# A change to a kernel

A Trainium2 kernel in raw Bass. Each change is traced through the code before it is run; then its result is given, and at the end why.

## The inputs

From the reference program:

~~~python
D_MODEL = 1024
BATCH = 1
SEQ = 512
DEPTH = 2
SSM_GROUP = 16
N_GROUPS = D_MODEL // SSM_GROUP
SSM_STATE = 64
DT_MIN = 1e-3
DT_MAX = 1e-1
N_HEADS = 8
QK_NOPE = 128
QK_ROPE = 64
V_HEAD = 128
Q_LORA = 384
KV_LORA = 256
ROPE_THETA = 10000.0
Q_BLOCK = 128
SM_SCALE = (QK_NOPE + QK_ROPE) ** -0.5
NEG_INF = -1e30
D_FF = 4 * D_MODEL
N_A_LAYERS = DEPTH // 2
N_B_LAYERS = DEPTH - N_A_LAYERS
DN_ALPHA = (2 * DEPTH) ** 0.25
DN_BETA = (8 * DEPTH) ** -0.25
LN_EPS = 1e-5
RMS_EPS = 1e-6
CHUNK = 64
N_KV_HEADS = 2
HEAD_DIM = 64
ATTN_WIDTH = N_HEADS * HEAD_DIM
ROPE_DIM = HEAD_DIM // 4
ROPE_THETA_2 = 500000.0
N_IDX_HEADS = 4
IDX_DIM = 64
TOPK_MAX = 256
SGU_CHUNK = 128
SGU_GROUPS = 8
SGU_WIDTH = D_MODEL - ATTN_WIDTH
SGU_GROUP_DIM = SGU_WIDTH // SGU_GROUPS
D_FF_2 = -(-(8 * D_MODEL) // (3 * 256)) * 256
PLE_DIM = 256
ALPHA = (2 * DEPTH) ** 0.25
BETA = (8 * DEPTH) ** -0.25
Q_COLS = N_HEADS * HEAD_DIM
KV_COLS = N_KV_HEADS * HEAD_DIM
IK_COLS = IDX_DIM
def setup_inputs(seed=0):
    out = dict(first_inputs(seed))
    for name, value in second_inputs(seed + 1).items():
        if name != "x":
            out[name + "_2"] = value
    return out
def setup_inputs(seed=0):
    import zlib
    import numpy as np
    out = dict(_drawn_inputs(seed))
    spreads = {}
    factors = {'ssm_lam_re': 64.0,
     'ssm_lam_im': 39.944,
     'ssm_log_dt': 40.568,
     'ssm_b_re': 53.68,
     'ssm_b_im': 54.608,
     'ssm_c_re': 54.0,
     'ssm_c_im': 54.256,
     'kv_norm_g': 8.0,
     'q_norm_g': 8.0,
     'sgu_b_2': 22.421,
     'sgu_ln_g_2': 90.073,
     'sgu_ln_b_2': 92.844}
    for name, (base, spread) in spreads.items():
        noise = np.random.default_rng([zlib.crc32(name.encode()), seed]).standard_normal(out[name].shape)
        drawn = base * np.exp(spread * noise) if base else spread * noise
        out[name] = __import__('jax').numpy.asarray(drawn.astype(out[name].dtype))
    for name, factor in factors.items():
        out[name] = (out[name] * factor).astype(out[name].dtype)
    return out
~~~

## The kernel

This version passes the check below. Parts that the changes do not touch are left out, as marked.

~~~python
import math
from contextlib import ExitStack
import concourse.bass as bass
from concourse import mybir
F32 = mybir.dt.float32
F32R = mybir.dt.float32r
I32 = mybir.dt.int32
BF16 = mybir.dt.bfloat16
ALU = mybir.AluOpType
ACT = mybir.ActivationFunctionType
AX = mybir.AxisListType
P = 128
D = 1024
S = 512
# ... lines 15 to 22 left out
G, GC, NS = 64, 16, 64
L = 8
NC = S // L
Q = G // 2
# ... lines 27 to 103 left out
def two_blocks(nc, w, out, last=99):
# ... lines 105 to 109 left out
    with ExitStack() as ctx:
        sems = {}
        def sem(name):
            if name not in sems:
                sems[name] = ctx.enter_context(nc.semaphore(name))
            return sems[name]
# ... lines 116 to 129 left out
        ident = at("ident", 112, [P, 240])
# ... lines 131 to 139 left out
        pw = at("pw", 116.75, [P, 2, 9, Q])
# ... lines 141 to 154 left out
        AR = 120.75
        hidh = at("hidh", AR, [P, 16, S], F32R)
        hidl = at("hidl", AR + 32, [P, 16, S], F32R)
        xc = at("xc", AR, [NC, L, D])
        xg = at("xg", 64, [NC, G, L * GC])
        yg = at("yg", AR, [NC, L, D])
        ab = at("ab", AR + 32, [P, 2, Q, L, GC])
        tm = at("tm", AR + 32, [P, L, 2, Q, GC])
        mt = [at("mt_re", AR + 64, [P, Q, P]), at("mt_im", 80, [P, Q, P])]
        ca = at("ca", 16, [P, Q, 2, L, GC])
        pa = [at("pa0", 0, [P, Q, GC]), at("pa1", 2, [P, Q, GC])]
        b_in = at("b_in", AR + 64, [P, 2, Q, GC])
        bb = at("bb", AR + 68, [P, 2, Q, GC])
        sc = at("sc", AR + 72, [P, 20, Q])
        lam = at("lam", AR + 76, [Q, 3, P])
        ldt = at("ldt", AR + 78, [Q, 2])
        cc = at("cc", AR + 80, [P, 2, Q, GC])
        cn = at("cn", 104, [P, 2, 8, 2, NS])
        kk = at("kk", 96, [P, 2, Q, GC])
        dbc = at("dbc", 100, [P, Q, 2, GC])
        uu = at("uu", 48, [P, G, NC])
        sst = at("sst", 64, [P, 2, Q, NC])
        hst = at("hst", 80, [P, 2, Q, NC])
# ... lines 178 to 182 left out
        a64t = at("a64t", AR + 85.5625, [P, 2, Q])
# ... lines 184 to 225 left out
        ps = ctx.enter_context(nc.psum_tensor("ps", [P, 8, 512], F32))
# ... lines 227 to 268 left out
        def wide(x):
            return x.unsqueeze(2).broadcast_to([P, Q, GC])
# ... lines 271 to 278 left out
        def _(sp):
# ... lines 280 to 287 left out
            sp.dma_start(xc[:], w["x"][0].rearrange("(c j) d -> c j d", j=L)).then_inc(sem("x_in"), 16)
# ... lines 289 to 310 left out
        def _(pool):
# ... lines 312 to 319 left out
            link(pool.memset(ident[:], 0.0))
# ... lines 321 to 325 left out
            link(pool.affine_select(out=ident[:], in_=ident[:], compare_op=ALU.not_equal, fill=1.0, base=0,
# ... lines 327 to 330 left out
            link(pool.tensor_copy(identb[:], ident[:, 0:P]))
# ... lines 332 to 346 left out
            for j in AB_POOL:
                ins = cmul(pool, link, ab[:, 0, :, j, :], ab[:, 1, :, j, :], wide(pw[:, 0, L - 1 - j, :]),
                           wide(pw[:, 1, L - 1 - j, :]), bb[:, 0], bb[:, 1], pa[0][:], pa[1][:])
                ins.then_inc(sem("ab_pool"), 1)
                pool.wait_ge(sem("ab_pool"), j - AB_POOL[0] + 1)
            pool.wait_ge(sem("c_rd"), 4)
            for i in range(L):
                wd = [wide(pw[:, x, i + 1, :]) for x in range(2)]
                for x, op in ((0, ALU.add), (1, ALU.subtract)):
                    pool.tensor_tensor(pa[0][:], cc[:, x], wd[0], ALU.mult)
                    link(pool.tensor_tensor(pa[1][:], cc[:, 1 - x], wd[1], ALU.mult))
                    ins = pool.tensor_tensor(ca[:, :, x, i, :], pa[0][:], pa[1][:], op)
                    if i < L - 1 or x == 0:
# ... lines 360 to 362 left out
            dm = ident[:, (L - 1) * GC:L * GC].unsqueeze(1).broadcast_to([P, Q, GC])
# ... lines 364 to 369 left out
            for a in range(2):
                pool.wait_ge(sem("kk_rd"), a + 1)
                pool.tensor_tensor(kk[:, a], kk[:, a], dbc[:, :, a, :], ALU.add).then_inc(sem("kk_ok"), 1)
# ... lines 373 to 437 left out
        def _(pe):
# ... lines 439 to 463 left out
                st["a"] += n
            def token_major(k_tiles, width, ah, al, ready=None, between=None, hidden=None, bank0=4,
                            tiles=None):
                k = 0
                while k < k_tiles:
                    s = st["g"] % 2
                    m = min(4 if width > 256 else 8, k_tiles - k)
                    if between and k + m == k_tiles:
                        between()
                    pe.wait_ge(lo_ready, st["g"] + 1)
                    if hidden:
                        pe.wait_ge(dve_l, hidden[0] + (k + m) // hidden[1])
                    def product(t, q):
                        return mm3(ps[:, bank0 + t, 0:width], ah[:, k + q, t * P:(t + 1) * P],
                                   al[:, k + q, t * P:(t + 1) * P],
                                   whi[:, s, q * width:(q + 1) * width], wlo[:, s, q * width:(q + 1) * width],
                                   k + q == 0, k + q == k_tiles - 1)
                    if ready is not None and k == 0:
                        pe.wait_ge(sem("xt_f"), ready + bank0 + TT)
                        for q in range(m):
                            pe.wait_ge(sem("xt_lo"), ready + q + 1)
                            for t in range(TT):
                                ins = product(t, q)
                        ins.then_inc(chunk_used, 1)
                        st["g"] += 1
                        k += m
                        continue
                    if ready is not None:
                        pe.wait_ge(sem("xt_lo"), ready + KD)
                    for t in range(TT):
                        if k == 0 and st["b"] > 0:
                            pe.wait_ge(b_free[t], st["b"])
                        if tiles is not None and k == 0:
                            pe.wait_ge(sem("xt_f"), tiles + bank0 + t + 1)
                        for q in range(m):
                            ins = product(t, q)
                        if k + m == k_tiles and t < TT - 1:
                            ins.then_inc(b_done, 1)
                    ins.then_inc(chunk_used, 1)
                    st["g"] += 1
                    k += m
                st["b"] += 1
            def to_channels(k):
                for t in range(TT):
                    pe.wait_ge(sem("ln_z"), TT * k + t + 1)
                    for c in range(KD // 2 if t < TT - 1 else KD):
                        for u in ([t] if c < KD // 2 else range(TT)):
                            ins = pe.transpose(ps[:, c, u * P:(u + 1) * P], res[:, u, c * P:(c + 1) * P], ident[:, 0:P])
                        if t == TT - 1:
                            ins.then_inc(sem("xt_pe"), 1)
            def turn(name, parts, banks=(0, 1, 2, 3), base=0):
                for n, piece in enumerate(parts):
                    if n >= len(banks):
                        pe.wait_ge(sem(name + "_rd"), base + n - len(banks) + 1)
                    for t in range(TT):
                        ins = pe.transpose(ps[:, banks[n % len(banks)], t * P:(t + 1) * P], piece(t), ident[:, 0:P])
                    ins.then_inc(sem(name + "_pe"), 1)
            pe.wait_ge(sem("lam_in"), 48)
            pe.wait_ge(sem("ident_ok"), 3)
            pe.wait_ge(sem("ldt_wide"), 1)
            for i in range(3):
                ins = pe.transpose(ps[:, 0, i * Q:(i + 1) * Q], lam[:, i, :], ident[0:Q, 0:Q])
            ins.then_inc(sem("lam_pe"), 1)
            pe.wait_ge(sem("c_in"), 64)
            for i in range(2):
                for n in range(8):
                    ins = pe.transpose(ps[:, 1 + 2 * i + n // 4, (n % 4) * P:(n % 4 + 1) * P],
                                       cn[:, i, n].rearrange("r d p -> r (d p)"), ident[:, 0:P])
            ins.then_inc(sem("c_pe"), 1)
            for n in range(8):
                if n >= 3:
                    pe.wait_ge(sem("u_rd"), n - 2)
                pe.wait_ge(sem("xg_ok"), n + 1)
                for gg in range(8):
                    ins = pe.transpose(ps[:, 5 + n % 3, gg * NC:(gg + 1) * NC], xg[:, 8 * n + gg, :],
                                       ident[0:NC, 0:NC])
                ins.then_inc(sem("u_pe"), 1)
            pe.wait_ge(sem("u_rd"), 8)
            pe.wait_ge(sem("ab_ok"), 1)
            pe.wait_ge(sem("ab_pool"), len(AB_POOL))
            pe.wait_ge(sem("ab_act"), 2)
            for m in range(16):
                if m >= 4:
                    pe.wait_ge(sem(f"mt_rd{m % 2}"), (m - 4) // 2 + 1)
                for qq in range(4):
                    ins = pe.transpose(ps[:, MB[m % 4], qq * P:(qq + 1) * P],
                                       ab[:, m // 8, 4 * (m % 8) + qq].rearrange("p j c -> p (j c)"), ident[:, 0:P])
                ins.then_inc(sem("mt_pe"), 1)
            for m in range(8):
                if m == 0:
                    pe.wait_ge(sem("mt_rd0"), 4)
                    pe.wait_ge(sem("mt_rd1"), 4)
                if m == 4:
                    pe.wait_ge(sem("mt_rd0"), 8)
                    pe.wait_ge(sem("mt_rd1"), 8)
                if m >= 2:
                    pe.wait_ge(sem(f"s_rd{m % 2}"), (m - 2) // 2 + 1)
                for qq in range(8):
                    q = 8 * (m % 4) + qq
                    for a in range(2):
# ... lines 564 to 583 stand in the diff
            for m in range(16):
                if m >= 2:
                    pe.wait_ge(sem("y_rd"), m - 1)
                for a in range(2):
                    for qq in range(2):
                        q = 2 * m + qq
                        o = ps[0:NC, 2 * (m % 2) + a, qq * P:(qq + 1) * P]
                        for r in range(2):
                            pe.matmul(o, hst[a * NS:(a + 1) * NS, r, q, :], ca[a * NS:(a + 1) * NS, q, r],
                                      start=r == 0, stop=False)
                        ins = pe.matmul(o, uu[:, 2 * q + a, :], tm[:, :, a, q, :], start=False, stop=True)
                ins.then_inc(sem("y_mm"), 1)
            pe.wait_ge(sem("y_rd"), 16)
            for c in range(KD):
                if c >= 4:
                    pe.wait_ge(sem("yt_lo"), c - 3)
                for j in range(L):
                    ins = pe.transpose(ps[:, c % 4, j * NC:(j + 1) * NC], yg[:, j, c * P:(c + 1) * P], ident[0:NC, 0:NC])
                ins.then_inc(sem("yt_pe"), 1)
            pe.wait_ge(sem("yt_lo"), KD)
            def relu_mlp(k):
                for half in range(2):
                    a0 = st["a"]
                    channel_major(8, KD, xh, xl, 2 if half == 0 else 0, KD * (k - 1) if half == 0 else None)
                    for n in range(2):
                        token_major(16, 512, hidh, hidl, hidden=(a0, 2))
            channel_major(KD, KD, xh, xl, 2)
            for n in range(2):
                token_major(KD, 512, hidh, hidl, hidden=(0, 1))
            to_channels(0)
            relu_mlp(1)
            to_channels(1)
            token_major(KD, KVL + ROPE, xh, xl, KD, bank0=0)
            def turn_kv():
                pe.wait_ge(sem("kv_ok"), 1)
                turn("kvl", [lambda t, c=c: ckv[:, t, c * P:(c + 1) * P] for c in range(2)] + [lambda t: krd[:, t, :]])
            token_major(KD, QL, xh, xl, between=turn_kv)
            pe.wait_ge(sem("kvl_rd"), 3)
            def keys(c):
                s = st["g"] % 2
                for h in range(4):
                    for k in range(2):
                        o = k * 1024 + h * 256
                        ins = mm3(ps[:, h, :], whi[:, s, o:o + P], wlo[:, s, o:o + P], ckvh[:, k, :], ckvl[:, k, :],
                                  k == 0, k == 1)
                return ins
            def values(c):
                s = st["g"] % 2
                for t in range(TT):
                    for k in range(2):
                        def part(x):
                            v = x[:, s, k * 1024:(k + 1) * 1024].rearrange("p (h n) -> p h n", h=4)
                            return v[:, :, NOPE:NOPE + VH]
                        ins = mm3(ps[:, 4 + t, :], ckvh[:, k, t * P:(t + 1) * P], ckvl[:, k, t * P:(t + 1) * P],
                                  part(whi), part(wlo), k == 0, k == 1)
                return ins
            pe.wait_ge(lo_ready, st["g"] + 1)
            keys(0).then_inc(sem("kn_pe"), 1)
            for t in range(TT):
                pe.wait_ge(b_free[t], st["b"])
            values(0).then_inc(chunk_used, 1)
            st["g"] += 1
            pe.wait_ge(sem("kn_rd"), 1)
            pe.wait_ge(sem("q_ok"), 1)
            turn("ql", [lambda t, c=c: cq[:, t, c * P:(c + 1) * P] for c in range(3)])
            pe.wait_ge(lo_ready, st["g"] + 1)
            pe.wait_ge(sem("v_rd"), 1)
            values(1).then_inc(sem("v_pe"), 1)
            pe.wait_ge(sem("ql_rd"), 3)
            keys(1).then_inc(chunk_used, 1)
            st["g"] += 1
            def turn_q_rope(c):
                pe.wait_ge(sem("qrope_ok"), c + 1)
                if c >= 2:
                    pe.wait_ge(sem("qrt_rd"), c - 1)
                for t in range(TT):
                    ins = pe.transpose(ps[:, 6 + c % 2, t * P:(t + 1) * P], qrt[:, t, c * P:(c + 1) * P], ident[:, 0:P])
# ... lines 661 to 690 left out
            def attention(name, score, value, pt, per, read=None):
# ... lines 692 to 700 left out
                for u, (h, t) in enumerate(units):
# ... lines 702 to 706 left out
                    for b in range(t + 1):
                        ins = pe.transpose(ps[:, 2 + u % 2, b * P:(b + 1) * P], pt[2][:, u % 3, b * P:(b + 1) * P],
                                           ident[:, 0:P])
# ... lines 710 to 733 left out
            for l in range(2):
# ... lines 735 to 750 left out
                def turn_sgu():
                    pe.wait_ge(sem("sgu_in"), 64 * (l + 1))
                    pe.wait_ge(sem("lg_rd"), 12 * (l + 1))
                    for g in range(SGG):
                        ins = pe.transpose(ps[:, g // 4, (g % 4) * P:(g % 4 + 1) * P], wsn[:, g, :], ident[:, 0:P])
                    ins.then_inc(sem("ws_pe"), 1)
                    pe.transpose(ps[:, 2, 0:SGG], bsn[:], ident[0:SGG, 0:SGG]).then_inc(sem("ws_pe"), 1)
# ... lines 758 to 806 left out
        def _(act):
# ... lines 808 to 813 left out
            def split(g, i=None):
# ... lines 815 to 820 left out
                act.activation(whi[:, s, 0:n], raw[:, s, 0:n], ACT.Copy).then_inc(hi_ready, 1)
            def channel_major(n, kind, first):
                g0, a0 = st["g"], st["a"]
                tail = 0 if all(c == chunk_cols[g0] for c in chunk_cols[g0:g0 + n + 2]) else 2
                def body(j, i):
                    pair = (a0 + j) % 2
                    a = a0 + j
                    act.wait_ge(chunk_used, val(g0 + j + 1, i, 2))
                    if a >= 1:
                        act.wait_ge(dve_f, val(a, i, 2))
                    if kind == "relu2":
                        act.activation(rt[:], ps[:, 2 * pair:2 * pair + 2, :].rearrange("p b n -> p (b n)"),
                                       ACT.Relu).then_inc(act_r, 1)
                    elif kind == "glu":
                        act.activation(rt[:, 0:S], ps[:, 2 * pair + 1, :], ACT.Sigmoid).then_inc(act_r, 1)
                    else:
                        act.activation(rt[:, 0:S], ps[:, 2 * pair, :], ACT.Silu).then_inc(act_r, 1)
                    split(g0 + j + 2, i)
                    act.wait_ge(dve_f, val(a + 1, i, 2))
                    idx = j if i is None else i * 2 + j
                    if kind == "relu2":
                        o = hidh[:, 2 * j:2 * j + 2, :] if i is None else hidh[:, bass.ds(i * 4 + 2 * j, 2), :]
                        act.activation(o, ft[:].rearrange("p (b n) -> p b n", b=2), ACT.Copy).then_inc(act_h, 1)
                    else:
                        o = hidh[:, j:j + 1, :] if i is None else hidh[:, bass.ds(i * 2 + j, 1), :]
                        act.activation(o, ft[:, 0:S].rearrange("p (b n) -> p b n", b=1), ACT.Copy).then_inc(act_h, 1)
                pairs(act, n, first, tail, body)
                st["g"] += n
                st["a"] += n
            def token_major(k_tiles, width, evac=None, hold=False, between=None, bank0=4):
                k = 0
                while k < k_tiles:
                    m = min(4 if width > 256 else 8, k_tiles - k)
                    if between and k + m == k_tiles:
                        between()
                    k += m
                    st["g"] += 1
                    if k == k_tiles:
                        if evac:
                            for t in range(TT):
                                if t < TT - 1:
                                    act.wait_ge(b_done, 3 * st["b"] + t + 1)
                                else:
                                    act.wait_ge(chunk_used, st["g"])
                                evac(t, ps[:, bank0 + t, 0:width])
                        st["b"] += 1
                    if not (hold and k == k_tiles):
                        split(st["g"] + 1)
            def row_norms(x, n0, var_sem, sd_sem, rs_sem, z_sem):
                for t in range(TT + 1):
                    if t < TT:
                        act.wait_ge(var_sem, n0 + t + 1)
                        act.activation(sd[:, t:t + 1], mv[:, t, 1:2], ACT.Sqrt, bias=consts[:, 0:1]).then_inc(sd_sem, 1)
                    if t > 0:
                        act.wait_ge(rs_sem, n0 + t)
                        act.activation(x[:, t - 1, :], x[:, t - 1, :], ACT.Identity, scale=rstd[:, t - 1:t],
                                       bias=nmr[:, t - 1:t]).then_inc(z_sem, 1)
            def norm(k, last=False, amid=False):
                row_norms(res, TT * k, sem("ln_var"), sem("ln_sd"), sem("ln_rs"), sem("ln_z"))
                for c in range(KD if not last else 0):
                    act.wait_ge(sem("xt_f"), KD * k + c + 1)
                    act.activation(xh[:, c, :], xf(c), ACT.Copy).then_inc(sem("xt_hi"), 1)
                    if amid and c == 2:
                        split(st["g"] + 1)
                if not amid:
                    split(st["g"] + 1)
            def trig(sn, cs, r, absr):
                act.activation(sn, r, ACT.Sin)
                link(act.activation(absr, r, ACT.Abs))
                return act.activation(cs, absr, ACT.Sin, scale=-1.0, bias=consts[:, 2:3])
            act.wait_ge(sem("pool_const"), 1)
            act.wait_ge(sem("lam_rd"), 1)
            act.activation(sc[:, 3, :], sc[:, 2, :], ACT.Exp).then_inc(sem("dt_ok"), 1)
            act.wait_ge(sem("ang_ok"), 1)
            act.activation(sc[:, 10, :], sc[:, 4, :], ACT.Exp).then_inc(sem("mag_ok"), 1)
            trig(sc[:, 8, :], sc[:, 9, :], sc[:, 6, :], sc[:, 7, :]).then_inc(sem("mag_ok"), 1)
            act.wait_ge(sem("x_in"), 16)
            for n in range(8):
                act.activation(xg[:, 8 * n:8 * n + 8, :].rearrange("p g (j c) -> p g j c", j=L),
                               xc[:, :, n * P:(n + 1) * P].rearrange("p j (g c) -> p g j c", g=8),
                               ACT.Copy).then_inc(sem("xg_ok"), 1)
            for n in range(8):
                act.wait_ge(sem("u_pe"), n + 1)
                act.activation(uu[:, 8 * n:8 * n + 8, :], ps[:, 5 + n % 3, :].rearrange("p (g c) -> p g c", g=8),
                               ACT.Copy).then_inc(sem("u_rd"), 1)
            act.wait_ge(sem("bb_ok"), 1)
            for r in range(2):
                act.activation(ab[:, r, :, L - 1, :], bb[:, r], ACT.Copy).then_inc(sem("ab_act"), 1)
            def mt_copy(m):
                act.wait_ge(sem("mt_pe"), m + 1)
                n = m % 8
                act.activation(mt[m // 8][:, 4 * n:4 * n + 4, :], ps[:, MB[m % 4], :].rearrange("p (q c) -> p q c", q=4),
                               ACT.Copy).then_inc(sem("mt_rd0"), 1)
            for m in range(0, 16, 2):
                mt_copy(m)
            for m in range(0, 8, 2):
                act.wait_ge(sem("s_pe"), m + 1)
                n = m % 4
# ... lines 919 to 930 stand in the diff
                 ang[:, 0, 0:128], ang[:, 1, 0:128])
            trig(sin2[:].rearrange("p t k -> p (t k)"), cos2[:].rearrange("p t k -> p (t k)"),
                 ang[:, 0, 128:160], ang[:, 1, 128:160]).then_inc(sem("trig_ok"), 1)
            for m in range(16):
                act.wait_ge(sem("y_mm"), m + 1)
                for a in range(2):
                    q0 = 2 * m
                    o = yg[:, :, q0 * 32:q0 * 32 + 64].rearrange("p j (q a c) -> p q a j c", q=2, a=2)[:, :, a]
                    v = ps[0:NC, 2 * (m % 2) + a, 0:256].rearrange("p (q j c) -> p q j c", q=2, j=L)
                    ins = act.activation(o, v, ACT.Gelu_apprx_tanh)
                ins.then_inc(sem("y_rd"), 1)
            for c in range(KD):
                act.wait_ge(sem("yt_pe"), c + 1)
                act.activation(xh[:, c, :].rearrange("p (n j) -> p n j", j=L),
                               ps[:, c % 4, :].rearrange("p (j n) -> p n j", j=L), ACT.Copy).then_inc(sem("yt_hi"), 1)
                if c == 5:
                    split(0)
            split(1)
            def relu_mlp(last_k):
                for half in range(2):
                    channel_major(8, "relu2", 0)
                    for n in range(2):
                        token_major(16, 512, hold=half == 1 and n == 1)
                norm(last_k)
            channel_major(KD, "glu", 2)
            token_major(KD, 512)
            token_major(KD, 512, hold=True)
            norm(0)
            relu_mlp(1)
            def keep(dst):
                def evac(t, src):
                    act.activation(dst(t), src, ACT.Copy).then_inc(b_free[t], 1)
                return evac
            def squares(dst, n, col):
                def evac(t, src):
                    act.activation(junk[:, col, t, 0:n], src[:, 0:n], ACT.Square, accum_out=mv[:, t, col:col + 1])
                    act.activation(dst[:, t, :], src, ACT.Copy).then_inc(b_free[t], 1)
                return evac
            def root(n, col):
                for t in range(TT):
                    act.wait_ge(b_free[t], st["b"])
                return act.activation(bst[:, :, col, 0:1], mv[:, :, col:col + 1], ACT.Sqrt, scale=1.0 / n,
                                      bias=consts[:, 1:2])
            def latent_high(name, high, gain):
                for c in range(high.shape[1]):
                    act.wait_ge(sem(name + "_pe"), c + 1)
                    act.activation(high[:, c, :], ps[:, c, :], ACT.Identity, scale=gain[:, c:c + 1])\
                       .then_inc(sem(name + "_hi"), 1)
            token_major(KD, KVL + ROPE, squares(ckv, KVL, 0), bank0=0)
            root(KVL, 0).then_inc(sem("kv_sd"), 1)
            token_major(KD, QL, squares(cq, QL, 1), between=lambda: latent_high("kvl", ckvh, kvg))
            root(QL, 1).then_inc(sem("q_sd"), 1)
            for c in range(2):
                st["g"] += 1
                if c == 0:
                    act.wait_ge(sem("kn_pe"), 1)
                else:
                    act.wait_ge(chunk_used, st["g"])
                act.activation(kn[:, 4 * c:4 * c + 4, :], ps[:, 0:4, :], ACT.Copy).then_inc(sem("kn_rd"), 1)
                if c == 0:
                    latent_high("ql", cqh, qg)
                split(st["g"] + 1)
            for c in range(5):
                if c < 4:
                    act.wait_ge(sem("qr_pe"), c + 1)
                    act.activation(qrt[:, :, c * P:(c + 1) * P], ps[:, 4 + c % 2, :].rearrange("p (t n) -> p t n", t=TT),
                                   ACT.Copy).then_inc(sem("qr_rd"), 1)
                    st["g"] += 1
                    split(st["g"] + 1)
                if c >= 1:
                    act.wait_ge(sem("qrt_pe"), c)
                    act.activation(qrT[:, c - 1, :], ps[:, 6 + (c - 1) % 2, :], ACT.Copy, scale=SM_SCALE)\
                       .then_inc(sem("qrt_rd"), 1)
            def attention(name, pt, per, dst):
                def exps(u):
                    n = (u % TT + 1) * P
# ... lines 1007 to 1012 left out
                def high(n0):
                    act.wait_ge(sem(name + "_o"), (n0 + 1) * per)
                    act.activation(xh[:, dst + n0, :], ps[:, 4 + n0 % 2, :], ACT.Copy).then_inc(sem(name + "_o_hi"), 1)
                exps(0)
                exps(1)
                for u in range(NH * TT):
# ... lines 1019 to 1024 left out
                    act.activation(pt[h % 2][:, 0:t + 1, t * P:(t + 1) * P],
                                   ps[:, 2 + u % 2, 0:(t + 1) * P].rearrange("p (b n) -> p b n", n=P),
                                   ACT.Copy).then_inc(sem(name + "_pt"), 1)
# ... lines 1028 to 1035 left out
            for l in range(2):
# ... lines 1037 to 1043 left out
                def index_turned():
                    for n, dst in enumerate([qiT[:, c, :] for c in range(2)] + [kiT[:]]):
                        act.wait_ge(sem("in_pe"), 3 * l + n + 1)
                        act.activation(dst, ps[:, n % 4, :], ACT.Copy).then_inc(sem("in_rd"), 1)
# ... lines 1048 to 1055 left out
                def sgu_turned():
                    act.wait_ge(sem("ws_pe"), 2 * l + 2)
                    act.activation(wsT[:], ps[:, 0:2, :].rearrange("p b (g n) -> p (b g) n", n=P), ACT.Copy)\
                       .then_inc(sem("ws_rd"), 1)
                    act.activation(bsT[:], ps[:, 2, 0:SGG], ACT.Copy).then_inc(sem("bs_rd"), 1)
# ... lines 1061 to 1065 left out
                for n in range(4):
                    act.wait_ge(sem("bo_pe"), 4 * l + n + 1)
                    act.activation(xh[:, 4 + n, :], ps[:, GATE_BANKS[n], :], ACT.Copy).then_inc(sem("bo_hi"), 1)
                for n, dst in enumerate([kT[:, c, :] for c in range(2)] + [qT[:, c, :] for c in range(4)]):
                    act.wait_ge(sem("qk_pe"), 6 * l + n + 1)
                    act.activation(dst, ps[:, SB[n % 4], :], ACT.Copy, scale=1.0 if n < 2 else HD ** -0.5)\
                       .then_inc(sem("qk_rd"), 1)
                attention(f"dsa{l}", pt2 + [pn2], 2, 0)
                def p_high():
                    for n in range(2):
                        act.wait_ge(sem("pt_pe"), 2 * l + n + 1)
                        act.activation(pTh[:, n, :], ps[:, n, :], ACT.Copy).then_inc(sem("pt_hi"), 1)
# ... lines 1078 to 1080 left out
                for n in range(2):
                    def ple_evac(t, src, n=n):
                        if n == 1:
                            act.wait_ge(sem("pg_ok"), 8 * l + t + 1)
                        act.activation(plt[:, t, :], src, ACT.Copy).then_inc(b_free[t], 1)
# ... lines 1086 to 1099 left out
        def _(dve):
# ... lines 1101 to 1175 left out
                    if res_n:
                        dve.wait_ge(sem("res_ok"), TT * (res_n - 1) + t + 1)
                    dve.scalar_tensor_tensor(out=r, in0=r, scalar=alpha, in1=src, op0=ALU.mult, op1=ALU.add)\
                       .then_inc(b_free[t], 1)
                    if half is not None:
                        dve.wait_ge(b_free[t], st["b"] + 1)
                        link(dve.bn_stats(bst[:, t, half, :], r))
                        if half == 1:
                            dve.bn_aggr(mv[:, t, :], bst[:, t, :, :].rearrange("p h k -> p (h k)")).then_inc(sem("ln_var"), 1)
                            if t > 0:
                                inverse(t - 1, sem("ln_sd"), TT * k + t, sem("ln_rs"))
                            if t == TT - 1:
                                inverse(t, sem("ln_sd"), TT * k + TT, sem("ln_rs"))
                return evac
            def norm(k, last=False, next_chunk=True):
                if k == 0:
                    dve.wait_ge(sem("lng_in"), 16 * (2 * N_LN + 2))
                for c in range(KD + 1 if not last else 0):
                    if c < KD:
                        dve.wait_ge(sem("xt_pe"), KD * k + c + 1)
                        dve.tensor_scalar(xf(c), ps[:, c, :], lng[:, k, 0, c:c + 1], lng[:, k, 1, c:c + 1],
                                          ALU.mult, ALU.add).then_inc(sem("xt_f"), 1)
                    if c > 0:
                        dve.wait_ge(sem("xt_hi"), KD * k + c)
                        dve.tensor_tensor(xl[:, c - 1, :], xf(c - 1), f32(xh[:, c - 1, :]), ALU.subtract)\
                           .then_inc(sem("xt_lo"), 1)
                if last:
                    dve.wait_ge(sem("lnp_in"), 32 * (k + 1))
                    for t in range(TT):
                        dve.wait_ge(sem("ln_z"), TT * k + t + 1)
                        link(dve.tensor_tensor(res[:, t, :], res[:, t, :], lnp[:, 0, :], ALU.mult))
                        dve.tensor_tensor(res[:, t, :], res[:, t, :], lnp[:, 1, :], ALU.add).then_inc(sem("out_ok"), 1)
                else:
                    dve.wait_ge(sem("xt_lo"), KD * (k + 1))
                if next_chunk:
                    split(st["g"] + 1)
            dve.wait_ge(sem("lam_in"), 48)
            dve.tensor_copy(lam[:, 2, :].rearrange("q (a p) -> q a p", a=2),
                            ldt[:].unsqueeze(2).broadcast_to([Q, 2, NS])).then_inc(sem("ldt_wide"), 1)
            def wrap(x, n):
                link(dve.tensor_scalar(n, x, 1 / (2 * math.pi), MAGIC, ALU.mult, ALU.add))
                link(dve.tensor_scalar(n, n, -MAGIC, None, ALU.add))
                for c in TWO_PI:
                    link(dve.scalar_tensor_tensor(out=x, in0=n, scalar=-c, in1=x, op0=ALU.mult, op1=ALU.add))
                return dve.tensor_scalar(x, x, -PI_IN, PI_IN, ALU.max, ALU.min)
            dve.wait_ge(sem("lam_pe"), 1)
            dve.tensor_copy(sc[:, 0:3, :], ps[:, 0, 0:3 * Q].rearrange("p (i q) -> p i q", i=3)).then_inc(sem("lam_rd"), 1)
            dve.wait_ge(sem("dt_ok"), 1)
            for i in range(2):
                link(dve.tensor_tensor(sc[:, 4 + i, :], sc[:, i, :], sc[:, 3, :], ALU.mult))
            link(dve.tensor_copy(sc[:, 6, :], sc[:, 5, :]))
            wrap(sc[:, 6, :], sc[:, 7, :]).then_inc(sem("ang_ok"), 1)
            dve.wait_ge(sem("mag_ok"), 2)
            link(dve.memset(pw[:, 0, 0, :], 1.0))
            link(dve.memset(pw[:, 1, 0, :], 0.0))
            link(dve.tensor_tensor(pw[:, 0, 1, :], sc[:, 10, :], sc[:, 9, :], ALU.mult))
            link(dve.tensor_tensor(pw[:, 1, 1, :], sc[:, 10, :], sc[:, 8, :], ALU.mult))
            link(dve.tensor_scalar(sc[:, 12, :], pw[:, 0, 1, :], -1.0, None, ALU.add))
            for o, a, b in ((13, 0, 0), (14, 1, 1)):
                link(dve.tensor_tensor(sc[:, o, :], sc[:, a, :], sc[:, b, :], ALU.mult))
            link(dve.tensor_tensor(sc[:, 13, :], sc[:, 13, :], sc[:, 14, :], ALU.add))
            link(dve.reciprocal(sc[:, 14, :], sc[:, 13, :]))
            link(dve.tensor_tensor(sc[:, 15, :], sc[:, 12, :], sc[:, 0, :], ALU.mult))
            link(dve.tensor_tensor(sc[:, 16, :], pw[:, 1, 1, :], sc[:, 1, :], ALU.mult))
            link(dve.tensor_tensor(sc[:, 15, :], sc[:, 15, :], sc[:, 16, :], ALU.add))
            link(dve.tensor_tensor(sc[:, 15, :], sc[:, 15, :], sc[:, 14, :], ALU.mult))
            link(dve.tensor_tensor(sc[:, 16, :], pw[:, 1, 1, :], sc[:, 0, :], ALU.mult))
            link(dve.tensor_tensor(sc[:, 17, :], sc[:, 12, :], sc[:, 1, :], ALU.mult))
            link(dve.tensor_tensor(sc[:, 16, :], sc[:, 16, :], sc[:, 17, :], ALU.subtract))
            link(dve.tensor_tensor(sc[:, 16, :], sc[:, 16, :], sc[:, 14, :], ALU.mult))
            for lo, n in ((1, 1), (1, 2), (1, 4)):
                top = n
                bc = lambda r: pw[:, r, top:top + 1, :].broadcast_to([P, n, Q])
                t0, t1 = (rt[:, 512 * i:512 * i + n * Q].rearrange("p (n q) -> p n q", n=n) for i in range(2))
                dve.wait_ge(sem("c_pe"), 1)
# ... lines 1251 to 1262 stand in the diff
                .then_inc(sem("bb_ok"), 1)
            dve.wait_ge(sem("bb_ok"), 1)
            for j in range(AB_POOL[0]):
                k = L - 1 - j
                ins = cmul(dve, link, ab[:, 0, :, j, :], ab[:, 1, :, j, :], wide(pw[:, 0, k, :]), wide(pw[:, 1, k, :]),
                           bb[:, 0], bb[:, 1], T0, T1)
# ... lines 1269 to 1274 stand in the diff
                dve.tensor_copy(mt[m // 8][:, 4 * n:4 * n + 4, :], ps[:, MB[m % 4], :].rearrange("p (q c) -> p q c", q=4))\
                   .then_inc(sem("mt_rd1"), 1)
            for m in range(1, 8, 2):
                dve.wait_ge(sem("s_pe"), m + 1)
                n = m % 4
                dve.tensor_copy(sst[:, m // 4, 8 * n:8 * n + 8, :], ps[:, 5 + m % 2, :].rearrange("p (q c) -> p q c", q=8))\
                   .then_inc(sem("s_rd1"), 1)
            NB = NC // SB_J
            dve.wait_ge(sem("s_rd0"), 4)
            dve.wait_ge(sem("s_rd1"), 4)
            def blocks(x):
                return x[:].rearrange("p a q (b j) -> p a q b j", j=SB_J)
            def at_j(x, j):
                return blocks(x)[:, :, :, :, bass.ds(j, 1)].rearrange("p a q b o -> p a q (b o)")
            e = rt[:, 0:512].rearrange("p (a q b) -> p a q b", a=2, b=NB)
            t0 = rt[:, 512:1024].rearrange("p (a q b) -> p a q b", a=2, b=NB)
            t1 = ft[:, 0:512].rearrange("p (a q b) -> p a q b", a=2, b=NB)
            def step(name, i, first, ar, ai, h, sv, h2, u0, u1):
                sm, n = sem(name), lambda k: i * 6 + (k - 6 * first)
                dve.tensor_tensor(u0, ar, h, ALU.mult).then_inc(sm, 1)
                dve.tensor_tensor(u1[:, 0], ai, h[:, 1], ALU.mult).then_inc(sm, 1)
                dve.tensor_tensor(u1[:, 1], ai, h[:, 0], ALU.mult).then_inc(sm, 1)
                dve.wait_ge(sm, n(3))
                dve.tensor_tensor(u0, u0, sv, ALU.add).then_inc(sm, 1)
                dve.wait_ge(sm, n(4))
                dve.tensor_tensor(h2[:, 0], u0[:, 0], u1[:, 0], ALU.subtract).then_inc(sm, 1)
                dve.tensor_tensor(h2[:, 1], u0[:, 1], u1[:, 1], ALU.add).then_inc(sm, 1)
                dve.wait_ge(sm, n(6))
            a64 = a64t[:]
            link(dve.tensor_copy(a64, pw[:, :, L, :]))
            for _ in range(3):
                x, y = a64[:, 0], a64[:, 1]
                dve.tensor_tensor(t1[:, 0, :, 0], x, x, ALU.mult)
                dve.tensor_tensor(t1[:, 0, :, 1], y, y, ALU.mult)
                link(dve.tensor_tensor(t1[:, 0, :, 2], x, y, ALU.mult))
                dve.tensor_tensor(x, t1[:, 0, :, 0], t1[:, 0, :, 1], ALU.subtract)
                link(dve.tensor_scalar(y, t1[:, 0, :, 2], 2.0, None, ALU.mult))
            a8r = pw[:, 0, L, :].unsqueeze(1).unsqueeze(3).broadcast_to([P, 2, Q, NB])
            a8i = pw[:, 1, L, :].unsqueeze(2).broadcast_to([P, Q, NB])
            link(dve.memset(hst[:, :, :, 0], 0.0))
            link(dve.tensor_copy(e, blocks(sst)[:, :, :, :, 0]))
            with dve.Fori(1, SB_J) as j:
                step("scan1", j, 1, a8r, a8i, e, at_j(sst, j), e, t0, t1)
            link(dve.tensor_copy(hst[:, :, :, SB_J], e[:, :, :, 0]))
            with dve.Fori(1, NB - 1) as b:
                def first_of(x, o):
                    return x[:, :, :, bass.ds(b * SB_J + o, 1)].rearrange("p a q o -> p a (q o)")
                step("carry", b, 1, a64[:, 0].unsqueeze(1).broadcast_to([P, 2, Q]), a64[:, 1], first_of(hst, 0),
                     e[:, :, :, bass.ds(b, 1)].rearrange("p a q o -> p a (q o)"), first_of(hst, SB_J),
                     t0[:, :, :, 0], t1[:, :, :, 0])
            with dve.Fori(0, SB_J - 1) as j:
                step("scan2", j, 0, a8r, a8i, at_j(hst, j), at_j(sst, j), at_j(hst, j + 1), t0, t1)
            dve.wait_ge(sem("pos_in"), 32)
            link(dve.tensor_copy(posf[:], posi[:]))
            v1 = ang[:, 0, 0:128].rearrange("p (t k) -> p t k", t=TT)
            v2 = ang[:, 0, 128:160].rearrange("p (t k) -> p t k", t=TT)
            link(dve.tensor_tensor(v1, posf[:, 0, :].unsqueeze(2).broadcast_to([P, TT, 32]),
                                   inv1[:].unsqueeze(1).broadcast_to([P, TT, 32]), ALU.mult))
            link(dve.tensor_tensor(v2, posf[:, 1, :].unsqueeze(2).broadcast_to([P, TT, 8]),
                                   inv2[:].unsqueeze(1).broadcast_to([P, TT, 8]), ALU.mult))
            wrap(ang[:, 0, :], ang[:, 1, :]).then_inc(sem("ang_ok"), 1)
            for c in range(KD):
                dve.wait_ge(sem("yt_hi"), c + 1)
                dve.tensor_tensor(xl[:, c, :].rearrange("p (n j) -> p n j", j=L),
                                  ps[:, c % 4, :].rearrange("p (j n) -> p n j", j=L),
                                  f32(xh[:, c, :]).rearrange("p (n j) -> p n j", j=L), ALU.subtract).then_inc(sem("yt_lo"), 1)
            split(0)
            split(1)
            def relu_mlp(k):
                for half in range(2):
                    channel_major(8, "relu2", 0)
                    for n in range(2):
                        token_major(16, 512, add_to_res(n, ALPHA if half == 0 else 1.0, n if half == 1 else None, k,
                                                        k if half == 0 else 0), hold=half == 1 and n == 1)
                norm(k)
# ... lines 1350 to 1548 left out
~~~

## The check

Each version is built for the chip and then run in the instruction-level simulator with its race detector on. The run must end, and the outputs must be finite and agree with the reference within bounds. A version can fail by a data race, a semaphore race, a deadlock, NaN or inf, wrong values, a read of memory that it has not written, or a refusal by the build. The simulator fills memory that was never written with NaN and refuses most reads of bytes that still belong to an earlier tile.

## Change 1, to the kernel above

~~~diff
--- before.py
+++ after.py
@@ -564,20 +564,21 @@
                         ins = pe.matmul(ps[a * NS:(a + 1) * NS, 5 + m % 2, qq * NC:(qq + 1) * NC],
                                         mt[m // 4][:, q, a * NS:(a + 1) * NS], uu[:, 2 * q + a, :], start=True, stop=True)
                 ins.then_inc(sem("s_pe"), 1)
+            pe.wait_ge(sem("c_rd"), 4)
             for a in range(2):
                 for q in range(Q):
                     for r in range(2):
                         ins = pe.matmul(ps[:, 1 + a, q * GC:(q + 1) * GC], ab[a * NS:(a + 1) * NS, r, q],
                                         cc[a * NS:(a + 1) * NS, r, q, :], start=r == 0, stop=r == 1)
-            ins.then_inc(sem("kk_pe"), 1)
-            pe.wait_ge(sem("kk_ok"), 2)
-            for i in range(L):
-                for a in range(2):
-                    n = 2 * i + a
-                    if n >= 2:
-                        pe.wait_ge(sem("tm_rd"), n - 1)
-                    pe.matmul(ps[:, 1 + n % 2, :], ident[:, (L - 1 - i) * GC:(L - 1 - i) * GC + P],
-                              kk[:, a].rearrange("p q c -> p (q c)"), start=True, stop=True).then_inc(sem("tm_pe"), 1)
+                ins.then_inc(sem("kk_pe"), 1)
+            for n in range(2 * L):
+                a, i = n // L, n % L
+                if i == 0:
+                    pe.wait_ge(sem("kk_ok"), a + 1)
+                if n >= 2:
+                    pe.wait_ge(sem("tm_rd"), n - 1)
+                pe.matmul(ps[:, 3 + n % 2, :], ident[:, (L - 1 - i) * GC:(L - 1 - i) * GC + P],
+                          kk[:, a].rearrange("p q c -> p (q c)"), start=True, stop=True).then_inc(sem("tm_pe"), 1)
             pe.wait_ge(sem("ca_ok"), 1)
             pe.wait_ge(sem("scan2"), 6 * (SB_J - 1))
             pe.wait_ge(sem("tm_rd"), 16)
@@ -919,12 +920,12 @@
                 act.activation(sst[:, m // 4, 8 * n:8 * n + 8, :], ps[:, 5 + m % 2, :].rearrange("p (q c) -> p q c", q=8),
                                ACT.Copy).then_inc(sem("s_rd0"), 1)
             for a in range(2):
-                act.wait_ge(sem("kk_pe"), 1)
+                act.wait_ge(sem("kk_pe"), a + 1)
                 act.activation(kk[:, a], ps[:, 1 + a, :].rearrange("p (q c) -> p q c", c=GC), ACT.Copy)\
                    .then_inc(sem("kk_rd"), 1)
             for n in range(16):
                 act.wait_ge(sem("tm_pe"), n + 1)
-                act.activation(tm[:, n // 2, n % 2], ps[:, 1 + n % 2, :].rearrange("p (q c) -> p q c", q=Q),
+                act.activation(tm[:, n % L, n // L], ps[:, 3 + n % 2, :].rearrange("p (q c) -> p q c", q=Q),
                                ACT.Copy).then_inc(sem("tm_rd"), 1)
             act.wait_ge(sem("ang_ok"), 2)
             trig(sin1[:].rearrange("p t k -> p (t k)"), cos1[:].rearrange("p t k -> p (t k)"),
@@ -1251,12 +1252,6 @@
                 cmul(dve, link, pw[:, 0, top + 1:top + 1 + n, :], pw[:, 1, top + 1:top + 1 + n, :],
                      pw[:, 0, 1:1 + n, :], pw[:, 1, 1:1 + n, :], bc(0), bc(1), t0, t1).then_inc(sem("pw_ok"), 1)
                 dve.wait_ge(sem("pw_ok"), {1: 1, 2: 2, 4: 3}[n])
-            for r in range(2):
-                for a in range(2):
-                    v = ps[a * NS:(a + 1) * NS, 1 + 2 * r:3 + 2 * r, :].rearrange("p b (q a c) -> p (b q) a c", a=2, c=GC)
-                    ins = dve.tensor_scalar(cc[a * NS:(a + 1) * NS, r], v[:, :, a, :], 1.0 - 2.0 * r, None, ALU.mult)
-                    ins.then_inc(sem("c_rd"), 1)
-            dve.wait_ge(sem("c_rd"), 4)
             dve.wait_ge(sem("b_in"), 32)
             T0, T1 = (x[:, 0:512].rearrange("p (q c) -> p q c", c=GC) for x in (rt, ft))
             cmul(dve, link, bb[:, 0], bb[:, 1], wide(sc[:, 15, :]), wide(sc[:, 16, :]), b_in[:, 0], b_in[:, 1], T0, T1)\
@@ -1269,6 +1264,12 @@
                 if j < AB_POOL[0] - 1:
                     link(ins)
             ins.then_inc(sem("ab_ok"), 1)
+            for r in range(2):
+                for a in range(2):
+                    v = ps[a * NS:(a + 1) * NS, 1 + 2 * r:3 + 2 * r, :].rearrange("p b (q a c) -> p (b q) a c", a=2, c=GC)
+                    ins = dve.tensor_scalar(cc[a * NS:(a + 1) * NS, r], v[:, :, a, :], 1.0 - 2.0 * r, None, ALU.mult)
+                    ins.then_inc(sem("c_rd"), 1)
+            dve.wait_ge(sem("c_rd"), 4)
             for m in range(1, 16, 2):
                 dve.wait_ge(sem("mt_pe"), m + 1)
                 n = m % 8
~~~

### Trace

1. The diff, in order.
   - PE: adds `pe.wait_ge(sem("c_rd"), 4)` before the kk matmuls.
   - PE: `kk_pe` now increments once per `a`. The tm loop becomes a-major, waits `kk_ok` at a+1, and writes banks 3 and 4 instead of 1 and 2.
   - ACT: waits `kk_pe` at a+1. The tm copies read banks 3/4 and write `tm[:, n % L, n // L]`.
   - DVE: the four `cc` evacuations (PSUM banks 1 to 4, `c_rd`) and their `wait_ge(c_rd, 4)` leave the place before `bb_ok`.
   - DVE: the same lines reappear after `ins.then_inc(sem("ab_ok"), 1)`, before the odd mt copies.

2. Added PE wait. The kk matmuls read `cc`, which DVE writes in four instructions, each incrementing `c_rd` by 1. The value 4 needs all of them. The increments come from one engine and nothing printed clears the semaphore, so the wait is well formed. DVE reaches them after `ab_ok`, and before them it depends on `c_pe` and `b_in`, neither of which lies behind this PE wait. No cycle appears here.

3. kk halves. For a=0, PE fills bank 1 with 32×16 = 512 columns and increments `kk_pe` to 1. ACT then copies bank 1 while PE writes bank 2, which is a different bank. For a=1 the value is 2 and ACT reads bank 2. Pool adds `dbc` into `kk[:, a]` after `kk_rd` reaches a+1 and raises `kk_ok`. PE reads `kk[:, 0]` after `kk_ok` 1, while Pool may be writing `kk[:, 1]`; those bytes are disjoint.

4. tm loop.
   - n=0: a=0, i=0, bank 3. n=1: i=1, bank 4. n=2: waits `tm_rd` 1, bank 3.
   - n=8: a=1, i=0, waits `kk_ok` 2 and `tm_rd` 7, bank 3.
   - n=15: i=7, waits `tm_rd` 14, bank 4.

   ACT writes `tm[:, n % 8, n // 8]`, so n=8 goes to `tm[:, 0, 1]`, matching i=0, a=1. The declared shape `[P, L, 2, Q, GC]` fits. The y loop reads all of it after `tm_rd` 16, and its own use of bank 3 also follows that wait.

5. Does tm overwrite `ab`, both at `AR + 32`? The first tm copy needs `tm_pe` 1, and that matmul follows every kk matmul on PE. Matmuls complete in program order, so the `ab` reads are finished. That closes.

6. Does the moved write to `cc` land on something live? `cc` is 2×32×16×4 = 4 KiB at `AR + 80`. `mt_re` is 16 KiB at `AR + 64`, ending exactly at `AR + 80`. `bb` and `b_in` lie below it. No new overlap comes from the printed addresses. Pool reads `cc` only after `pool.wait_ge(sem("c_rd"), 4)`, which stands after its ab loop.

7. Moved PSUM reads. PE wrote C with `ps[:, 1 + 2 * i + n // 4, ...]`: i=0 uses banks 1 and 2, i=1 uses banks 3 and 4. DVE reads `1 + 2 * r:3 + 2 * r`, the same four banks. What keeps PE from reusing them before these reads? Formerly the reads and the `c_rd` wait preceded `bb_ok` and `ab_ok` on DVE, so PE's `ab_ok` wait covered them. Now `ab_ok` is raised first.

8. PE's next transposes write `ps[:, MB[m % 4], ...]`. The definition of `MB` is left out, so its values must be bounded from printed lines.
   - The four entries must differ. Groups 0 to 3 are issued with no mt wait, and each needs its own unread bank; groups m and m+4 are guarded by the `mt_rd` waits.
   - At the start of the s loop, PE waits `mt_rd0` 4 and `mt_rd1` 4. Issuing groups 14 and 15 already required value 6 of each, covering groups up to 11. Groups 12 to 15 may all be unread, filling all four MB banks.
   - s group 0 then writes bank 5 and group 1 bank 6 (`5 + m % 2`), before the `m == 4` wait for 8. In the passing version MB therefore cannot contain 5 or 6.

   The remaining banks are 0, 1, 2, 3, 4 and 7. Four distinct choices out of these include at least two of banks 1 to 4. The overlap with C's banks is forced, whatever the exact list.

9. Is there another order between DVE's C reads and those transposes? The PE waits before m=0 are `u_rd` 8, `ab_ok` 1, `ab_pool` `len(AB_POOL)`, and `ab_act` 2.
   - `u_rd` comes from ACT copies of banks 5 to 7.
   - `ab_ok` is raised by the last DVE cmul, ahead of the moved reads.
   - `ab_pool` comes from Pool's loop, whose printed `c_rd` wait stands after it. Its left-out earlier part cannot be read, though its ab products need only `bb` and `pw`.
   - `ab_act` follows ACT's wait on `bb_ok`, now also earlier than the reads.

   The new PE `c_rd` wait stands after the mt and s loops, far too late. For m=0 to 3 there is no `mt_rd` wait at all.

10. Consequence by hand. With `ab_ok` = 1 and the Pool and ACT parts done, PE issues four transposes for each of groups 0 to 3 across all four MB banks. DVE has four `tensor_scalar` reads still to perform, with `c_rd` perhaps 0. At least two MB banks hold C columns not yet read. On a late DVE those columns become `ab` transposes and `cc` is wrong. The Trainium skill's PSUM page says a TensorE write and a VectorE read of one bank and quadrant need a semaphore between them, and that the hardware does not arbitrate. If Pool's ab share is slower than DVE, values may survive, yet no semaphore expresses that order.

11. Could it deadlock instead? DVE's odd mt copies wait behind its own C reads, whose `c_pe` is long met, and for `mt_pe`, which PE's transposes supply. PE's group 5 waits `mt_rd1` 1, which DVE supplies later. Everything proceeds.

12. Weighing. The kk split, the tm reordering, the index change and the late PE wait all hold. The fault is the reuse of C's banks by the mt transposes without waiting for `c_rd`, met before any changed kk or tm work. The missing order exists on every schedule, while altered values depend on timing. The forecast is that the race detector reports a PSUM access conflict between PE's mt transposes and DVE's `cc` evacuation. The only residue of doubt is an unseen Pool wait in the left-out lines.

Verdict before the run: it fails with a data race (chance of passing: 5 in 100).

### Result

The version failed with a data race.

~~~text
PsumBankConflict: PSUM bank conflict (core 0): PE WRITE(ps) and the earlier DVE READ(ps) both use PSUM bank 3, partitions 0-31, and nothing orders them: the earlier instruction is DVE instruction #85 and engine PE is only synchronized with DVE instructions through #82.
Prior Instruction I-13140 : DVE TensorScalarPtr out=[dt.float32@cc_100_set+512:[[1024, 64], [1, 512]]] in=[dt.float32@ps_set+1536:[[4096, 64], [32, 32], [1, 16]], -1] op0=AluOpType.mult reverse0=False op1=AluOpType.bypass reverse1=False apply_transpose=False is_tensor_scalar_addr=False is_scalar_tensor_tensor=False is_tensor_tensor_scan=False negate_second_output=False  update:S[c_rd]++1
Current Instruction I-1473 :  PE Matmult wait:S[ab_act]>=2 out=[dt.float32@ps_set+1536:[[4096, 128], [1, 128]]] in=[dt.float32@ident_58_set:[[240, 128], [1, 128]], dt.float32@ab_88_set:[[8192, 128], [1, 128]]] start_tensor_calc=True stop_tensor_calc=True is_transpose=True tile_size=(128, 128) tile_position=(0, 0) 
~~~

## Trying a fix

Steps 7 to 10 found this fault: PE's `ab` transpose, after its `ab_act` wait, writes bank 3 while DVE #85, a `cc` evacuation incrementing `c_rd`, is unordered; PE knows DVE only through #82. PE needs `c_rd` 4 before the mt loop, covering every C bank.

~~~diff
--- before.py
+++ after.py
@@ -543,4 +543,5 @@
             pe.wait_ge(sem("ab_pool"), len(AB_POOL))
             pe.wait_ge(sem("ab_act"), 2)
+            pe.wait_ge(sem("c_rd"), 4)
             for m in range(16):
                 if m >= 4:
@@ -565,5 +566,4 @@
                                         mt[m // 4][:, q, a * NS:(a + 1) * NS], uu[:, 2 * q + a, :], start=True, stop=True)
                 ins.then_inc(sem("s_pe"), 1)
-            pe.wait_ge(sem("c_rd"), 4)
             for a in range(2):
                 for q in range(Q):
~~~

All four C reads now precede PE's first mt transpose, and the earlier wait still covers the `cc` reads in the kk matmuls. DVE reaches those reads through `c_pe`, `b_in` and its own products, none behind this wait, so no cycle appears. The new use of banks 3 and 4 follows `mt_rd` 8 on both semaphores. Left-out Pool lines and a hidden fault in the reordered tm work leave a small risk. Chance of passing: 93 in 100.

The patched version passed the check.

The pass confirms that `c_rd` 4 before the mt loop orders the C reads, and that the later wait was not needed as well; the patched version was not run on a chip. The patch cures the fault. The reads stay below `ab_ok`, and the kk and tm reordering stands. It gives up any overlap of PE's transposes with the four reads. Another mend would be to put the four reads back ahead of the `ab_ok` increment, which takes back the move; that was not run.

## Why change 1 failed

The rule comes from the message, backed by the Trainium skill's PSUM page: accesses by two engines to one bank and quadrant need a semaphore between them. Before the change, DVE read C and waited for `c_rd` ahead of `bb_ok` and `ab_ok`, so PE's `ab_ok` wait covered the reads. On a chip, C may be overwritten before it is read, or an overlapping access may raise `PSUM_COLLISION` with wrong data. Lucky timing could hide it.

The trace in hindsight. The forecast was right. Steps 7 to 9 decided it, and they hold. Step 8 worked without the left-out `MB`: distinct entries, with banks 5 and 6 excluded, force the reuse of at least two of banks 1 to 4. Step 9 left open an unseen wait in Pool's omitted lines; the message settles that, since PE's synchronization with DVE stops short of the read. The patched version passed with its `c_rd` wait moved before the transposes, so the rest of the change, which step 12 held to be sound, passed the check too. Step 10's claim that values may survive when Pool is slow remains not run.

To carry over. When PSUM reads move below a semaphore increment that a later writer of those banks waits on, check that the writer's first write there is still ordered after the reads themselves, for example by a wait on them or on a later compute instruction of their engine, and not only its use of the data they produced.
